# A change to a kernel

A Trainium2 kernel in raw Bass. Each change is traced through the code before it is run; then its result is given, and at the end why.

## The inputs

From the reference program:

~~~python
D_MODEL = 1024
BATCH = 1
SEQ = 256
DEPTH = 2
CHUNK = 64
EPS = 1e-6
ROPE_BASE = 10000.0
RET_HEADS = 4
RET_DIM = 128
RET_VDIM = 128
ATT_HEADS = 8
ATT_DIM = 64
ATT_LEFT_CHUNKS = 8
REL_CLIP = 128
REL_SIZE = CHUNK - 1 + REL_CLIP + 1
SB_HEADS = 16
SB_DIM = 64
SB_BLOCK = 128
N_EXPERTS = 16
N_GROUPS = 4
TOP_K = 2
D_EXPERT = 512
N_EVEN = (DEPTH + 1) // 2
N_ODD = DEPTH // 2
RET_W = RET_HEADS * RET_DIM
RET_VW = RET_HEADS * RET_VDIM
ATT_W = ATT_HEADS * ATT_DIM
EVEN_IN = 2 * RET_W + 2 * RET_VW + 3 * ATT_W
EVEN_MIX = RET_VW + ATT_W
EVEN_SPLITS = (RET_W, 2 * RET_W, 2 * RET_W + RET_VW, 2 * RET_W + 2 * RET_VW,
               2 * RET_W + 2 * RET_VW + ATT_W, 2 * RET_W + 2 * RET_VW + 2 * ATT_W)
SB_W = SB_HEADS * SB_DIM
ODD_IN = 3 * SB_W
HEAD_DIM = 64
ROPE_DIM = HEAD_DIM // 4
ROPE_THETA = 500000.0
Q_BLOCK = 128
FOX_HEADS = D_MODEL // (2 * HEAD_DIM)
NSA_HEADS = D_MODEL // (2 * HEAD_DIM)
NSA_KV_GROUPS = 2
NSA_HPG = NSA_HEADS // NSA_KV_GROUPS
def setup_inputs(seed=0):
    out = dict(first_inputs(seed))
    for name, value in second_inputs(seed + 1).items():
        if name != "x":
            out[name + "_2"] = value
    return out
def setup_inputs(seed=0):
    import zlib
    import numpy as np
    out = dict(_drawn_inputs(seed))
    spreads = {}
    factors = {'att_q_norm_g': 8.0,
     'att_k_norm_g': 3.837,
     'ev_cmp_pos_k_2': 29.431,
     'ev_cmp_pos_v_2': 4.089,
     'od_lambda_2': 8.0,
     'od_subln_g_2': 64.0,
     'att_rel_bias': 3.241}
    for name, (base, spread) in spreads.items():
        noise = np.random.default_rng([zlib.crc32(name.encode()), seed]).standard_normal(out[name].shape)
        drawn = base * np.exp(spread * noise) if base else spread * noise
        out[name] = __import__('jax').numpy.asarray(drawn.astype(out[name].dtype))
    for name, factor in factors.items():
        out[name] = (out[name] * factor).astype(out[name].dtype)
    return out
~~~

## The kernel

This version passes the check below. Parts that the changes do not touch are left out, as marked.

~~~python
import concourse.bass as bass
from concourse import mybir
from contextlib import ExitStack
import numpy as np
F32 = mybir.dt.float32
F32R = mybir.dt.float32r
I32 = mybir.dt.int32
ALU = mybir.AluOpType
ACT = mybir.ActivationFunctionType
AX = mybir.AxisListType
S, D = 256, 1024
TB = S // 128
KD = D // 128
CHUNK = 64
RET_HEADS, RET_DIM = 4, 128
ATT_HEADS = 8
HD = 64
EXPERTS, GROUPS, PER_GROUP, D_EXP = 16, 4, 4, 512
D_FF = 2816
EVEN_IN, ODD_IN, EV_IN, OD_IN = 3584, 3072, 2848, 3072
MEM_HEADS, MEM_W = 4, 256
CMP_N = 15
SLOTS = 128
RING = 3
TILE = 2048
SPLITS = 3
NEG = -1.0e30
EPS = 1e-6
FFN_STEP = 256
# ... lines 30 to 36 stand in the diff
class Count:
    def __init__(self, sem, at=0):
        self.sem, self.at, self.n = sem, at, 0
    def up(self):
        self.n += 1
        return self.sem, 1
    def now(self):
        return self.sem, self.at + self.n
class Plan:
    def __init__(self):
        self.tiles, self.chunks, self.turns, self.splits = [], [], {}, []
        self.pe_tiles = self.halves = 0
        self.evac = {"act": 0, "dve": 0}
        self.loads = [0] * RING
        self.summed = 0
        self.n_turns = 0
    def tile(self, user="pe", split=True):
        n = len(self.tiles)
        self.loads[n % RING] += 16
        t = dict(n=n, slot=n % RING, loaded=self.loads[n % RING], user=user, size=TILE)
        if user == "pe":
            t["order"] = self.pe_tiles
            self.pe_tiles += 1
            if split:
                t["split"] = len(self.splits)
                self.splits.append(n)
        else:
            t["order"] = self.summed
            self.summed += 1
        self.tiles.append(t)
        return n
    def tiles_of(self, count, **kind):
        return [self.tile(**kind) for _ in range(count)]
    def chunk(self, tile, last, evac):
        if last:
            ready = ("weights_used", self.tiles[tile]["order"] + 1)
        else:
            self.halves += 1
            ready = ("chunk_ready", self.halves)
        self.evac[evac] += 1
        self.chunks.append(dict(q=len(self.chunks), tile=tile, ready=ready, evac=evac, done=self.evac[evac]))
        return len(self.chunks) - 1
    def turn(self, name, items):
        self.turns[name] = (self.n_turns, items)
        self.n_turns += items
def make_plan():
    p = Plan()
    st = {"ada": []}
    def group(name, evac, width=512):
        ts = p.tiles_of(2)
        for t in ts:
            p.tiles[t]["size"] = 4 * width
        st.setdefault(name, []).append((ts, [p.chunk(ts[1], tb == 1, evac) for tb in range(TB)]))
    def proj(name, cols, evac):
        for j in range(-(-cols // 512)):
            group(name, evac, min(512, cols - 512 * j))
    def ada(count):
        for _ in range(count):
            kind = dict(user="pe", split=False) if len(st["ada"]) in ADA_ON_PE else dict(user="ada")
            st["ada"].append(p.tiles_of(2, **kind))
    def experts(l):
        st[f"moe{l}"] = p.tiles_of(PASSES * PASS_TILES)[0]
    def feed_forward(l):
        st[f"ffn{l}"] = p.tiles_of(3 * FFN_STEPS)[0]
        p.evac["dve"] += 4
    def cross(l):
        t = p.tile()
        st[f"caq{l}"] = (t, [p.chunk(t, i == 1, "act") for i in range(2)])
        t = p.tile()
        st[f"cao{l}"] = (t, [p.chunk(t, i == 3, "dve") for i in range(4)])
    for l in range(2):
        p.turn(f"mem{l}", KD)
        st[f"kv{l}"] = []
        for _ in range(2):
            ada(1)
            st[f"kv{l}"].append([p.chunk(None, False, "act") for i in range(2)])
    p.turn("a0h1", KD)
    for j in range(7):
        group("even_in", "act")
        if j in ADA_EVEN:
# ... lines 117 to 148 left out
def build(nc, a, out):
# ... lines 150 to 152 left out
    with ctx:
# ... lines 154 to 202 left out
        before = CS[:, 128:256]
        strict = CS[:, 128:512]
        upto = CS[:, 512:640]
        after = CS[:, 640:768]
# ... lines 207 to 230 left out
        ADA_ON_DVE = [j for j in range(24) if j not in ADA_ON_PE]
# ... lines 232 to 564 left out
        def _(eng):
# ... lines 566 to 681 left out
            def modulate_a0(x):
                j, bank = 8 + x, 6 + x % 2
                if x >= 2:
                    eng.wait_ge(mod_taken, 8 + x - 1)
                if j not in ADA_ON_PE:
                    modulate(j, bank)
                    return
                for i, t in enumerate(st["ada"][j]):
                    loaded(t)
                    w = slot(t).rearrange("p (k n) -> p k n", k=4)
                    for k in range(4):
                        at = 4 * i + k
                        mm = eng.matmul(B[bank][:, :], CF[:, at:at + 1].to_broadcast([128, 128]), w[:, k, :],
                                        start=at == 0, stop=at == KD - 1)
                    mm.then_inc(*used.up())
# ... lines 697 to 908 left out
                    exact_chunk(q, [(w[:, k, i * 128:(i + 1) * 128], MEM_HT[l][:, k, :]) for k in range(KD)])
            def mem_values(l):
                qs, w = st[f"kv{l}"][1], MEM_WEIGHTS[2 * l + 1]
                eng.wait_ge(kv_loaded[2 * l + 1], 16)
                for tb, q in enumerate(qs):
                    exact_chunk(q, [(MEM_HT[l][:, k, tb * 128:(tb + 1) * 128], w[:, k, :]) for k in range(KD)])
            eng.wait_ge(consts_loaded, CONSTS)
            turn_normed("mem0")
            turns_taken("mem0")
            mem_keys(0)
            turn("mem1", lambda i, tb: NB[:, tb, i * 128:(i + 1) * 128])
            turns_taken("mem1")
            modulation((2, 3))
            mem_values(0)
            modulation((2, 3))
            mem_keys(1)
            modulation((2, 3))
            mem_values(1)
            modulation((2, 3))
            eng.wait_ge(mod_taken, 4)
            turn_normed("a0h1")
            P0 = pview(EVEN_IN)
            def turn_a0(x, at):
                if x >= 2:
                    eng.wait_ge(a0_taken, x - 1)
                for i in range(2):
                    for tb in range(TB):
                        dst = B[x % 2][:, i * S + tb * 128:i * S + (tb + 1) * 128]
                        mm = eng.transpose(dst, P0[:, tb, at + i * 128:at + (i + 1) * 128], ident)
                mm.then_inc(a0_turned, 1)
            def retention_scores(h):
                b, kT, qT = B[(2, 3, 0, 1)[h]], QK[:, 4 + h, :], QK[:, h, :]
                eng.matmul(b[:, 0:256], kT[:, 0:128], qT, start=True, stop=True)
                eng.matmul(b[:, 256:384], kT[:, 128:256], qT[:, 128:256], start=True, stop=True)\
                    .then_inc(ret_scores, 1)
            def retention_values(h):
                eng.wait_ge(ret_decayed, (1, 2, 3, 4)[h])
                if h == 2:
                    eng.wait_ge(ret_decayed, 4)
                at = 256 * (h % 2)
                b, s_, v = B[2 + h // 2], SCR[:, h, :], (lambda jb: P0[:, jb, 1024 + 128 * h:1152 + 128 * h])
                eng.matmul(b[:, at:at + 128], s_[:, 0:128], v(0), start=True, stop=True)
                eng.matmul(b[:, at + 128:at + 256], s_[:, 128:256], v(0), start=True, stop=False)
                eng.matmul(b[:, at + 128:at + 256], s_[:, 256:384], v(1), start=False, stop=True).then_inc(ret_values, 1)
            def in_even(j):
                if j in (1, 2, 4, 5):
                    modulation((2, 3))
                if j == 3:
                    eng.wait_ge(a0_rotated, 1)
                    for x in range(4):
                        turn_a0(x, 256 * x)
                if j == 5:
                    eng.wait_ge(a0_normed, 1)
                    for x in range(4):
                        turn_a0(4 + x, 2048 + 256 * x)
                    eng.wait_ge(mod_taken, 8)
                    eng.wait_ge(a0_taken, 4)
                    for h in range(2):
                        retention_scores(h)
            def within_even(j):
                if j == 6:
                    eng.wait_ge(a0_taken, 8)
                    for h in range(2, RET_HEADS):
                        retention_scores(h)
            project("even_in", fresh=by_pair, between=in_even, halfway=within_even)
            for h in range(RET_HEADS):
                retention_values(h)
            eng.wait_ge(copied["act"], chunks[st["even_in"][5][1][1]]["done"])
            modulate_a0(0)
            modulate_a0(1)
            def in_a0(t):
                if t == 0:
                    modulate_a0(2)
                if t == 1:
                    modulate_a0(3)
                    eng.wait_ge(a0_mixed, 1)
                    for k in range(RET_HEADS):
                        for tb in range(TB):
                            at = S * (k % 2) + 128 * tb
                            block, by = of_normed(k, tb)
# ... lines 989 to 999 stand in the diff
            eng.wait_ge(mod_taken, 16)
            eng.wait_ge(out_split, PAIR_OUTS["a0"])
            project("even_out")
            turn_normed("a0h2")
            turns_taken("a0h2")
            experts(0)
            turn_normed("a1h1")
            project("odd_in", fresh=by_pair, between=lambda j: modulation((2, 3)) if 2 <= j else None)
            eng.wait_ge(mod_taken, 20)
            P1 = pview(ODD_IN)
            eng.wait_ge(copied["act"], chunks[st["odd_in"][-1][1][-1]]["done"])
            turn("a1qk", lambda i, tb: P1[:, tb, i * 128:(i + 1) * 128])
            turns_taken("a1qk")
            def stick_scores(t, stop):
                b = stick_banks(t)
                for e in range(2):
                    eng.matmul(b[:, e, :], stick_ident, stick_mask, start=True, stop=False)
                for to, keys, asks in ((slice(0, 256), slice(0, 128), slice(0, 256)),
                                       (slice(256, 384), slice(128, 256), slice(128, 256))):
                    for e in range(2):
                        rows = slice(HD * e, HD * (e + 1))
                        mm = eng.matmul(b[:, e, to], QK[rows, 8 + t, keys], QK[rows, t, asks], start=False,
                                        stop=stop and to.stop == 384)
                return mm
            eng.wait_ge(stick_consts, 1)
            for t in range(STICKS + 2):
                if t < STICKS:
                    if t >= STICK_SETS:
                        eng.wait_ge(stick_probs, t - STICK_SETS + 1)
                    stick_scores(t, True).then_inc(stick_scored, 1)
                if 1 <= t <= STICKS:
                    eng.wait_ge(stick_logs, t)
                    stick_scores(t - 1, False)
                    b, L = stick_banks(t - 1), stick_logs_at(t - 1)
                    for e in range(2):
                        eng.matmul(b[:, e, :], minus_upto, L[:, e, :], start=False, stop=False)
                        mm = eng.matmul(b[:, e, 128:256], minus_ones, L[:, e, 256:384], start=False, stop=True)
                    mm.then_inc(stick_summed, 1)
                if t >= 2:
                    eng.wait_ge(stick_probs, t - 1)
                    if t >= 3:
                        eng.wait_ge(stick_split, t - 2)
                    A = stick_probs_at(t - 2)
                    for e in range(2):
                        h, rows = 2 * (t - 2) + e, slice(HD * e, HD * (e + 1))
                        v = [P1[:, jb, 2048 + HD * h:2048 + HD * (h + 1)] for jb in range(TB)]
                        eng.matmul(B[6][rows, 0:256], v[0], A[:, e, 0:256], start=True, stop=False)
                        mm = eng.matmul(B[6][rows, 128:256], v[1], A[:, e, 256:384], start=False, stop=True)
                    mm.then_inc(stick_valued, 1)
                if t in (2, 4, 6, 8):
                    modulation((7,))
            eng.wait_ge(mod_taken, 24)
            eng.wait_ge(stick_split, STICKS)
            project("odd_out")
            turn_normed("a1h2")
            turns_taken("a1h2")
            experts(1)
            P2 = pview(EV_IN)
            LF = ST[:, 0:256].rearrange("p (t n) -> p t n", t=TB)
            HC = ST[:, 0:60]
            def sparse_source(i, tb):
                return P2[:, tb, 1544 + i * 128:1672 + i * 128] if i < 4 else KD4[:, tb, i - 4, :]
            def in_ev(j):
                if j == 3:
                    eng.wait_ge(b0_roped, 1)
                    turn("b0sparse", sparse_source)
                if j == 4:
                    eng.wait_ge(gates_copied, 1)
                    eng.wait_ge(cmp_dve, 1)
                    for i, t in enumerate(st["cmp"]):
                        loaded(t)
                        w1 = slot(t).rearrange("p (k n) -> p k n", k=16)
                        for k in range(16):
                            mm = eng.matmul(B[2 + i][:, 0:31], w1[:, k, :], XS[i][:, k, :], start=(k == 0), stop=(k == 15))
                        mm.then_inc(*used.up())
            def within_ev(j):
                if j == 4:
                    turns_taken("b0sparse")
                    eng.matmul(B[2][:, 0:128], LF[:, 0, :], upto, start=True, stop=True)
                    eng.matmul(B[2][:, 128:256], LF[:, 0, :], ones, start=True, stop=False)
# ... lines 1080 to 1207 left out
        def _(eng):
# ... lines 1209 to 1496 left out
            def take_a0(x, gain=1.0):
                eng.wait_ge(a0_turned, x + 1)
                eng.activation(QK[:, 2 * x:2 * x + 2, :].rearrange("p k n -> p (k n)"), B[x % 2][:, :], ACT.Copy, scale=gain)\
                    .then_inc(a0_taken, 1)
            for j, (ts, qs) in enumerate(st["even_in"]):
# ... lines 1502 to 1511 left out
                if j == 3:
                    for x in range(4):
                        take_a0(x)
                if j == 5:
                    for x in range(4):
                        take_a0(4 + x, AG[:, x // 2:x // 2 + 1])
# ... lines 1518 to 1682 left out
        def _(eng):
# ... lines 1684 to 1742 left out
            def project(name, end=len(plan.splits), between=lambda j: None, before=()):
                for j, (ts, _) in enumerate(st[name]):
                    if j in before:
                        ada_steps(KD)
# ... lines 1747 to 1902 left out
            def ada_steps(count):
                for _ in range(count):
                    n, k = divmod(ada_at[0], KD)
                    if n == len(ADA_ON_DVE):
                        return
                    ada_at[0] += 1
                    j = ADA_ON_DVE[n]
                    acc, t = ada_sum(j)[1], tiles[st["ada"][j][k // 4]]
                    w = slot(t["n"]).rearrange("p (k n) -> p k n", k=4)[:, k % 4]
                    if k % 2 == 0:
                        eng.wait_ge(w_loaded[t["slot"]][k % 4 // 2], t["loaded"])
                    if k == 0:
                        if n >= 4:
                            eng.wait_ge(mod_ready, n - 1)
                        ins = eng.tensor_scalar(acc, w, CF[:, 0:1], None, ALU.mult)
                    else:
                        if k % 2 == 0:
                            eng.wait_ge(ada_summed, 4 * n + k // 2)
                        else:
                            settle()
                        ins = eng.scalar_tensor_tensor(out=acc, in0=w, scalar=CF[:, k:k + 1], in1=acc, op0=ALU.mult,
                                                       op1=ALU.add)
                    ins.then_inc(*(vec.up() if k % 2 == 0 else (ada_summed, 1)))
            ada_taken = [0]
            def ada_take(j, banks, room=None):
# ... lines 1928 to 1930 left out
                if j in ADA_ON_PE:
# ... lines 1932 to 1939 left out
                else:
                    new = bank[:, 0:4]
                    if j in ADA_ON_PE:
# ... lines 1943 to 2125 left out
                    experts_pass(moe, p + PASSES * l, p + 5 * l, p,
                                 lambda i: p * PASS_TILES + (first["order"] + i + 1), low_at, False)
                at_split[0] += PASSES * PASS_TILES
                add_scattered(moe, l, 4 * l)
                over = eng.value_load(FLAG[0:1, 0:1], min_val=0, max_val=1)
                with eng.If(over == 1):
                    experts_pass(ovf[l], 0, 5 * l + 4, 0, lambda i: i + 1, None, True)
                    add_scattered(ovf[l], l, 0)
                finish_x()
            def feature(i):
                return HT[:, i, :]
            eng.memset(FINI[:, :], 0.0).then_inc(moe["y_taken"], 1)
            eng.memset(EPS_[:, :], EPS).then_inc(eps_ready, 1)
            eng.wait_ge(c_ready, 1)
            ada_steps(KD)
            normalise(lambda tb: PR[:, tb * D:(tb + 1) * D])
            eng.wait_ge(consts_loaded, CONSTS)
            take_turned("mem0", feature, lambda i: (GM[:, 10, i:i + 1], None))
            ada_steps(KD)
            take_turned("mem1", lambda i: MEM_HT[1][:, i, :], lambda i: (GM[:, 11, i:i + 1], None))
            ada_steps(KD)
            ada_take(0, (2, 3))
            eng.wait_ge(turned, turns["mem1"][0] + KD)
            eng.wait_ge(x_loaded, 16)
            norm_x()
            ada_steps(KD)
            for j in (1, 2, 3):
                ada_take(j, (2, 3))
            splits(tiles[st["even_in"][0][0][0]]["split"] + 2)
            eng.wait_ge(scales_ready, 1)
            take_turned("a0h1", feature, lambda i: (SCL[:, 0, i:i + 1], MOD[:, 0, i:i + 1]), True)
            eng.wait_ge(more_loaded, MORE)
            eng.tensor_scalar(AG[:, 0:1], AG[:, 0:1], HD ** -0.5, None, ALU.mult).then_inc(*vec.up())
            P0 = pview(EVEN_IN)
            def in_even(j):
                if j in (1, 2, 4, 5):
                    ada_take((0, 4, 5, 0, 6, 7)[j], (2, 3))
                if j == 2:
                    eng.wait_ge(copied["act"], chunks[st["even_in"][1][1][1]]["done"])
                    eng.wait_ge(late_loaded, LATE)
                    tmp = [NB[:, i // 2, (i % 2) * 512:(i % 2 + 1) * 512].rearrange("p (h n) -> p h n", h=8) for i in range(4)]
                    for tb in range(TB):
                        rotate(P0[:, tb, 0:1024].rearrange("p (h n) -> p h n", h=8), wide(cos_a[:, tb].unsqueeze(1), 128, 8, 64),
                               wide(sin_a[:, tb].unsqueeze(1), 128, 8, 64), 64, tmp)
                    eng.memset(FINI[:, :], 0.0).then_inc(a0_rotated, 1)
                if j == 3:
                    eng.wait_ge(a0_squared, 4)
                    for x in range(2):
                        for tb in range(TB):
                            to = 16 * tb + 8 * x
                            ins = eng.tensor_reduce(VAR[:, to:to + 8], a0_squares(tb, 2 + x).rearrange("p (h n) -> p h n", h=8),
                                                    AX.X, ALU.add)
                    ins.then_inc(var_ready, 1)
                if j == 4:
                    root(32)
                    eng.wait_ge(copied["act"], chunks[st["even_in"][3][1][1]]["done"])
                    for tb in range(TB):
                        q = P0[:, tb, 2048:3072].rearrange("p (h n) -> p h n", h=16)
                        ins = V(q, q, wide(RSD[:, 16 * tb:16 * tb + 16].unsqueeze(2), 128, 16, HD), ALU.mult)
                    ins.then_inc(a0_normed, 1)
            project("even_in", tiles[st["even_in"][-1][0][1]]["split"] + 1, in_even, ADA_EVEN)
            eng.wait_ge(more_loaded, MORE)
            for h in range(RET_HEADS):
                eng.wait_ge(ret_scores, h + 1)
                V(SCR[:, h, :], B[(2, 3, 0, 1)[h]][:, 0:384], SCR[:, h, :], ALU.mult).then_inc(ret_decayed, 1)
            eng.wait_ge(bias_masked, 1)
            room = P0[:, 0, 512:1024]
            def take_a0(x):
                ada_take(8 + x, (6 + x % 2,), room)
            take_a0(0)
            take_a0(1)
            def in_a0(t):
                if t == 0:
                    root(8)
                    eng.wait_ge(copied["act"], chunks[st["even_in"][-1][1][-1]]["done"])
                    for h in range(RET_HEADS):
                        for tb in range(TB):
                            at = 256 * (h % 2) + 128 * tb
                            ins = eng.scalar_tensor_tensor(out=NB[:, tb, 128 * h:128 * (h + 1)], in0=B[2 + h // 2][:, at:at + 128],
                                                           scalar=RSD[:, 4 * tb + h:4 * tb + h + 1],
# ... lines 2206 to 2228 stand in the diff
            add_projected("even_out", 0)
            norm_x()
            take_turned("a0h2", feature, lambda i: (SCL[:, 1, i:i + 1], MOD[:, 0, 24 + i:25 + i]))
            experts(0)
            norm_x()
            take_turned("a1h1", feature, lambda i: (SCL[:, 2, i:i + 1], MOD[:, 1, i:i + 1]), True)
            def in_odd(j):
                if j >= 2:
                    ada_take(14 + j, (2, 3))
            eng.tensor_scalar(minus_upto, before, 1.0, None, ALU.subtract).then_inc(*vec.up())
            eng.tensor_scalar(minus_ones, ones, -1.0, None, ALU.mult).then_inc(*vec.up())
            eng.tensor_copy(stick_ident, ident).then_inc(*vec.up())
            eng.tensor_scalar(stick_mask, strict, 1.0, 2.0 ** 100, ALU.subtract, ALU.mult).then_inc(*vec.up())
            settle()
            eng.memset(FINI[:, :], 0.0).then_inc(stick_consts, 1)
            project("odd_in", tiles[st["odd_in"][-1][0][1]]["split"] + 1, in_odd, range(1, 1 + ADA_ODD))
            take_turned("a1qk", lambda i: QK[:, i, :], lambda i: (HD ** -0.5, None) if i < 8 else None)
            for t in range(STICKS + 3):
                if t >= 3:
                    eng.wait_ge(stick_high, t - 2)
                    V(HL[:, t - 3, :], B[6][:, 0:S], HH[:, t - 3, :].bitcast(F32), ALU.subtract).then_inc(stick_split, 1)
                if t < STICKS:
                    eng.wait_ge(stick_log, t + 1)
                    g = stick_logs_at(t)
                    eng.scalar_tensor_tensor(out=g, in0=stick_banks(t), scalar=0.0, in1=g, op0=ALU.max, op1=ALU.add)\
                       .then_inc(stick_logs, 1)
                    ada_steps(4)
                if t in (2, 4, 6, 8):
                    ada_take(19 + t // 2, (7,))
                if t >= STICKS:
                    splits(at_split[0] + 1)
            add_projected("odd_out", 0)
            norm_x()
            take_turned("a1h2", feature, lambda i: (SCL[:, 3, i:i + 1], MOD[:, 1, 24 + i:25 + i]))
            experts(1)
            norm_whole_x()
            low_parts(KD, lambda k: GM[:, 4, k:k + 1])
            P2 = pview(EV_IN)
            ANG, N_, CSB = SCR[:, 0, 0:32], SCR[:, 0, 32:64], SCR[:, 4, 0:32]
            a4 = ANG.rearrange("p (c t n) -> p c t n", c=2, t=TB)
            POSF = SCR[:, 0, 64:66]
            eng.tensor_copy(POSF, PI[:, :]).then_inc(*vec.up())
            settle()
            for c in range(2):
                V(a4[:, c], wide(POSF.unsqueeze(2), 128, TB, 8), wide(inv_freq.unsqueeze(1), 128, TB, 8), ALU.mult)\
                    .then_inc(*vec.up())
            settle()
            TWO_PI = 2.0 * np.pi
            MAGIC = 12582912.0
            c1 = 6.28125
            c2 = 0.0019350051879882812
            c3 = TWO_PI - c1 - c2
            for c in range(2):
                n_, x_ = N_.rearrange("p (c n) -> p c n", c=2)[:, c], ANG.rearrange("p (c n) -> p c n", c=2)[:, c]
                eng.tensor_scalar(n_, x_, 1.0 / TWO_PI, 0.25 * (1 - c), ALU.mult, ALU.add).then_inc(*vec.up())
            for op in (MAGIC, -MAGIC):
                settle()
                eng.tensor_scalar(N_, N_, op, None, ALU.add).then_inc(*vec.up())
            for c_ in (c1, c2, c3):
                settle()
                eng.scalar_tensor_tensor(out=ANG, in0=N_, scalar=-float(c_), in1=ANG, op0=ALU.mult, op1=ALU.add)\
                   .then_inc(*vec.up())
            settle()
            eng.tensor_scalar(ANG[:, 0:16], ANG[:, 0:16], float(np.pi / 2), None, ALU.add).then_inc(*vec.up())
            settle()
            eng.tensor_scalar(ANG, ANG, 3.1415925, -3.1415925, ALU.min, ALU.max).then_inc(ask_act, 1)
            zf = SCR[:, 4, 0:16].rearrange("p (t n) -> p t n", t=TB)
            az = SCR[:, 1, 0:16].rearrange("p (t n) -> p t n", t=TB)
            LF = ST[:, 0:256].rearrange("p (t n) -> p t n", t=TB)
            T = [NB[:, i // 2, (i % 2) * 512:(i % 2 + 1) * 512] for i in range(4)]
            def rope_heads(P, at, count):
                for tb in range(TB):
                    v = P[:, tb, at:at + count * HD].rearrange("p (h n) -> p h n", h=count)
                    tmp = [x[:, 0:count * 8].rearrange("p (h n) -> p h n", h=count) for x in T]
                    rotate(v, wide(ROPE[:, 0, tb].unsqueeze(1), 128, count, 8),
                           wide(ROPE[:, 1, tb].unsqueeze(1), 128, count, 8), 8, tmp)
            HCb, Hx, u = NB[:, 0, 800:862], ST[:, 0:60], ST[:, 60:120]
            mx, sm = NB[:, 0, 896:912], NB[:, 0, 912:928]
            CP4 = CP.rearrange("p t (h c) -> p t h c", c=16)
            CPh = CP.rearrange("p t (h c) -> p (t h) c", c=16)
# ... lines 2309 to 2608 left out
~~~

## The check

Each version is built for the chip and then run in the instruction-level simulator with its race detector on. The run must end, and the outputs must be finite and agree with the reference within bounds. A version can fail by a data race, a semaphore race, a deadlock, NaN or inf, wrong values, a read of memory that it has not written, or a refusal by the build. The simulator fills memory that was never written with NaN and refuses most reads of bytes that still belong to an earlier tile.

## Change 1, to the kernel above

~~~diff
--- before.py
+++ after.py
@@ -30,7 +30,7 @@
 FFN_STEPS = D_FF // FFN_STEP
 PASSES = GROUPS
 ADA_EVEN, ADA_A0, ADA_ODD, ADA_A1 = (0, 1, 3, 4, 5, 6), 6, 4, 4
-ADA_ON_PE = (10, 12, 14)
+ADA_ON_PE = ()
 EVEN_ORDER = [0, 1, 4, 5, 2, 6, 3]
 PASS_TILES = 6 * PER_GROUP
 EV_ORDER = [3, 4, 5, 0, 1, 2]
@@ -989,11 +989,9 @@
                             mm = eng.transpose(B[2 + k // 2][:, at:at + 128], block, by)
                         if k % 2:
                             mm.then_inc(feature_turned, 2)
-                    modulate_a0(4)
                     features_wait(RET_HEADS)
-                if t == 3:
-                    modulate_a0(5)
-                    modulate_a0(6)
+                if 2 <= t <= 4:
+                    modulate_a0(t + 2)
             attention(Pairs("a0", P0), in_a0)
             modulate_a0(7)
             ada[0] += 2 + ADA_A0
@@ -2206,23 +2204,20 @@
                                                            in1=P0[:, tb, 1536 + 128 * h:1664 + 128 * h], op0=ALU.mult, op1=ALU.mult)
                     ins.then_inc(a0_mixed, 1)
                     ada_steps(KD)
+                    take_a0(2)
                 if t == 1:
-                    take_a0(2)
                     for i in range(2):
                         parts[0] += 2
                         eng.wait_ge(features_high, parts[0])
                         hl, hh = [ap[:, 2 * i:2 * i + 2, :].rearrange("p k n -> p (k n)") for ap in (HL, HH)]
                         V(hl, B[2 + i][:, :], hh.bitcast(F32), ALU.subtract).then_inc(features_split, 2)
+                    ada_steps(KD)
                     take_a0(3)
-                if t == 2:
-                    take_a0(4)
+                if 2 <= t <= 5:
                     ada_steps(KD)
-                if t == 4:
-                    take_a0(5)
-                    ada_steps(KD)
+                    if t < 5:
+                        take_a0(t + 2)
                 if t == 5:
-                    take_a0(6)
-                if t == 6:
                     take_a0(7)
             attention(Pairs("a0", P0), (), in_a0)
             splits(at_split[0] + 2)
~~~

### Trace

1. The hunks in order.
   - Hunk 1 sets `ADA_ON_PE` from `(10, 12, 14)` to `()`. In the plan the tiles of modulation pieces 10, 12 and 14 become `user="ada"`. `ADA_ON_DVE` grows from 21 to 24 entries. `modulate_a0` and `ada_take` lose their PE branch.
   - Hunk 2 is on the PE queue. `modulate_a0(4)` leaves t == 1, and `modulate_a0(5)` and `modulate_a0(6)` leave t == 3. `modulate_a0(t + 2)` now runs at t = 2, 3, 4. It touches banks 6 and 7, `mod_taken` and whatever `modulate` signals.
   - Hunk 3 is on the vector queue. `take_a0(2)` moves to t == 0 after `ada_steps(KD)`. At t == 1 a new `ada_steps(KD)` stands between the feature splits and `take_a0(3)`. At t = 2 to 5 each turn sums one piece, and takes 4, 5, 6 and 7 follow. It touches the sums, the weight slots, `ada_summed`, `mod_ready` and `features_high`.

2. Does the number of summing steps still fit? Before the change there are 4 × KD at the start, 6 × KD through `ADA_EVEN`, 3 × KD in `in_a0`, 4 × KD in `odd_in` (`range(1, 1 + ADA_ODD)`), and eight sticks with `ada_steps(4)`, which is 4 × KD (STICKS being 8, as 16 heads go by twos). That is 21, the old length of `ADA_ON_DVE`. After the change `in_a0` holds 6, so the total is 24, the new length. The count closes. It also shows that, without relying on the function's early return, no left-out place is needed to supply more steps.

3. Which piece does each turn sum? On entry to the a0 attention, 4 + 6 = 10 pieces are summed, n = 0 to 9. With an empty `ADA_ON_PE`, n equals j. New order: t = 0 sums 10, t = 1 sums 11, t = 2 sums 12, t = 3 sums 13, t = 4 sums 14, t = 5 sums 15. Takes: t = 0 takes 10, t = 1 takes 11, t = 2, 3, 4 take 12, 13, 14, and t = 5 takes 15. Each take follows its own sum on the vector queue, so that order is sound.

4. Does the reuse of the sums block? `eng.wait_ge(mod_ready, n - 1)` for n = 10 asks 9. For n = 11 it asks 10, for n = 12 it asks 11, and for n = 15 it asks 14. The increment is in the left-out `modulate`. If it is one per piece, n = 11 needs pieces 0 to 9, and `modulate_a0(0)` and `modulate_a0(1)` finish 8 and 9 before the attention. This wait is not the obstacle for 10 or 11.

5. Turn 0, both queues. The PE runs `modulate_a0(2)`, so j = 10, bank 6. It waits `mod_taken` at 8 + 1 = 9, which `take_a0(0)` supplies on the vector side. It now calls `modulate(10, 6)`, since 10 is no longer in `ADA_ON_PE`, and so needs the sum of piece 10. The vector queue at t == 0 computes the mixed heads, increments `a0_mixed`, sums piece 10, then takes it. Can this pair block? The mixed heads read banks 2 and 3, filled by `retention_values`, which precede the attention on the PE. The vector sum of 10 stands before its take, so the PE can proceed and then the take can. What each attention loop does around the callback is left out. On the printed lines turn 0 closes.

6. Turn 1 on the PE, in printed order:
   - `modulate_a0(3)`: j = 11, bank 7, waits `mod_taken` at 10, then `modulate(11, 7)`;
   - `eng.wait_ge(a0_mixed, 1)`;
   - the transposes of four feature blocks, with `mm.then_inc(feature_turned, 2)` at k = 1 and k = 3.

   The piece's sum has to be complete when `modulate(11, 7)` reads it. That function's body is left out, but its operand is the result of `ada_steps` for n = 11, made on another queue, so it must be waited for. The Trainium skill (architecture overview) says that engines run in parallel and synchronise only through semaphores.

7. Turn 1 on the vector queue, in printed order:
   - for i = 0: `parts[0] += 2`, `eng.wait_ge(features_high, parts[0])`, then the subtraction into `HL` from `B[2 + i]`;
   - the same for i = 1;
   - `ada_steps(KD)`, n = 11;
   - `take_a0(3)`.

   What raises `features_high`? The subtraction takes `B[2 + i]`, the banks the PE transposes into at t == 1, and `hh`, the rounded half. The half is made from those same banks after `feature_turned`; its writer is left out. The first of these increments follows the PE's transposes at k = 0 and 1.

8. Is there a cycle? The PE cannot reach the transposes until `modulate(11, 7)` gets the sum of piece 11. The vector queue cannot reach the sum of piece 11 until `features_high` rises by 2, which needs those transposes. Neither instruction can be overtaken. Waits sit in each queue's program order, and the one reordering the Trainium skill (TensorE) describes is a weight load pulled ahead of matmuls in flight; matmuls stay in program order.

9. Could the sum of 11 have been made earlier? In the old code `ADA_ON_DVE[10]` was 11, because 10 belonged to the PE. The `ada_steps(KD)` at t == 0 therefore made piece 11, one turn ahead of `modulate_a0(3)`. Now the same call makes piece 10, and step 2 found the 24 summing steps all accounted for on printed lines. No spare call lies between the two turns. The lead has been lost.

10. Could `features_high` be met by an older count? `parts[0]` is cumulative and grows by 2 per half, matching `feature_turned` by 2. The features made at a0 are the ones awaited. `a0_mixed` orders those transposes after the new `NB` contents, so none can come early.

11. The remaining turns, briefly. At t = 2, 3 and 4 the PE's `modulate_a0(t + 2)` meets sum n = t + 10 and take t + 2 of the same turn, with no feature wait between. `take_a0(7)` at t == 5 needs the PE's `modulate_a0(7)`, printed after `attention(...)`. Whether the PE's later attention work needs the vector queue past that take lies in left-out lines. It was at t == 6 before, so this is a second possible stall. Operands are the old ones, so no new build rule is met.

12. Weighing. The t == 1 circle between `modulate_a0(3)` and the feature splits holds on every schedule. It comes before the possible stall at t == 5. The forecast is a hang: the PE waits for the sum of piece 11, the vector queue for `features_high`, and the engine that makes that half waits for `feature_turned`.

Verdict before the run: it deadlocks (chance of passing: 4 in 100).

### Result

The version deadlocked.

~~~text
DeadlockException: Deadlock detected!
simulate(): machine quiescent with 25 timeline(s) still parked — deadlock:
  Core 0: PE waits for DVE, DVE waits for ACT, ACT waits for PE.
  The program has branches, so an instruction said to be still to come may never run.
  Core 0: PE is stuck at I-2158 (Matmult, kernel.py:676): ada_summed (Sem116) is 44 and must be >= 48. DVE I-10532 (TensorScalarPtr, kernel.py:1921
~~~

## Trying a fix

Steps 8 and 9 found it: PE's 44 against 48 on `ada_summed` is piece 11 missing, at four increments a piece. The cut message ends at a DVE `TensorScalarPtr`, likely its awaited summing step. Sum 11 must precede `features_high`; step 11's early `take_a0(7)` risks the same circle.

~~~diff
--- before.py
+++ after.py
@@ -2207,4 +2207,5 @@
                     take_a0(2)
                 if t == 1:
+                    ada_steps(KD)
                     for i in range(2):
                         parts[0] += 2
@@ -2212,5 +2213,4 @@
                         hl, hh = [ap[:, 2 * i:2 * i + 2, :].rearrange("p k n -> p (k n)") for ap in (HL, HH)]
                         V(hl, B[2 + i][:, :], hh.bitcast(F32), ALU.subtract).then_inc(features_split, 2)
-                    ada_steps(KD)
                     take_a0(3)
                 if 2 <= t <= 5:
@@ -2218,5 +2218,5 @@
                     if t < 5:
                         take_a0(t + 2)
-                if t == 5:
+                if t == 6:
                     take_a0(7)
             attention(Pairs("a0", P0), (), in_a0)
~~~

Sum 11 now needs only its weights and `mod_ready` at 10, likely supplied by pieces 0 to 9, so the PE can reach the transposes. The summing count stays 24. `take_a0(7)` returns to the turn where it worked, after sum 15. The main risk is a left-out wait between the callbacks at turns 2 to 4, where sums and takes now share a turn with the PE's pieces. Chance of passing: 85 in 100.

The patched version passed the check.

The run confirms that summing piece 11 ahead of the feature loop cures the stall (not run on a chip). It does not show that the second hunk was needed: the risk in `take_a0(7)` at t == 5 was a guess at left-out lines. It takes back one line of the change and holds that take one turn longer, which is more order than the reported fault needs. No other printed place needs mending.

## Why change 1 failed

The deciding rule comes from the code, confirmed by the message: waits block in program order on each queue, so a sum may not stand behind a wait that its own consumer can release only after it has got that sum. The Trainium skill's hang page lists unsatisfiable waits as a cause. A chip would hang too (not run). Before the change `ADA_ON_DVE[10]` was 11, so the call at t == 0 supplied that sum one turn early.

The trace in hindsight. The forecast of the trace was right, by the real cause. Steps 6 to 9 decided it, and they hold. The recount agrees: 4 + 6 + 3 + 4 + 4 = 21 pieces before, 24 after. The failing run settles what steps 6 and 7 took from left-out lines: the body of `modulate` waits on the sum, and ACT is the third engine. The message is cut before it names the semaphore that DVE waits for; that it is `features_high` rests on the printed order of the vector queue and on the pass once sum 11 stands ahead of that wait. Step 11's possible second stall, `take_a0(7)` at t == 5, was never put to a run printed here: the failing version stopped earlier, and the patched version has that take at t == 6. Its pass is therefore no evidence of such a stall. It does show that the same-turn takes at t = 2, 3 and 4 do not block. Step 2's STICKS of 8 was inferred from the head count; step 4's increment of one per piece rested on a left-out line.

To carry over. When work moves between engines and renumbers a shared sequence of partial sums, recompute which item each remaining call produces, and check that no producer now sits behind a wait that its own consumer can release only after it has got that producer's item.
